# A change to a kernel

A Trainium2 kernel in raw Bass. Each change is traced through the code before it is run; then its result is given, and at the end why.

## The inputs

From the reference program:

~~~python
D_MODEL = 1024
BATCH = 1
SEQ = 1024
DEPTH = 1
HEAD_DIM = 64
Q_BLOCK = 128
EPS = 1e-6
A_HEADS = 8
A_W = A_HEADS * HEAD_DIM
B_HEADS = 8
B_W = B_HEADS * HEAD_DIM
B_Q_RANK = 256
B_KV_RANK = 128
IDX_HEADS = 8
IDX_DIM = 32
IDX_TOPK_MAX = 256
C_GROUPS = ((128, 1), (512, 4), (2048, 16))
C_HEADS_PER_GROUP = 4
C_HEADS = C_HEADS_PER_GROUP * len(C_GROUPS)
C_W = C_HEADS * HEAD_DIM
IN_WIDTHS = (A_W, A_W, A_W, A_HEADS, A_W,
             B_Q_RANK, B_KV_RANK, IDX_DIM, IDX_HEADS, B_W,
             C_W, C_W, C_W, C_W,
             D_MODEL, D_MODEL, D_MODEL)
D_IN = sum(IN_WIDTHS)
kernel_name = "hybrid_fox_dsa_dilated_gated"
F32 = jnp.float32
_drawn_inputs = setup_inputs
def setup_inputs(seed: int = 0) -> dict:
    key = jax.random.key(seed)
    ks = jax.random.split(key, 16)
    nrm = lambda k, shape, fan_in: jax.random.normal(k, shape, F32) * (fan_in ** -0.5)
    return {
        "x": jax.random.normal(ks[0], (BATCH, SEQ, D_MODEL), F32),
        "norm_g": 1.0 + 0.05 * jax.random.normal(ks[1], (DEPTH, D_MODEL), F32),
        "w_in": nrm(ks[2], (DEPTH, D_MODEL, D_IN), D_MODEL),
        "b_forget": 1.0 + 0.5 * jax.random.normal(ks[3], (DEPTH, A_HEADS), F32),
        "g_cq": 1.0 + 0.05 * jax.random.normal(ks[4], (DEPTH, B_Q_RANK), F32),
        "w_uq": nrm(ks[5], (DEPTH, B_Q_RANK, B_W), B_Q_RANK),
        "w_uq_idx": nrm(ks[6], (DEPTH, B_Q_RANK, IDX_HEADS * IDX_DIM), B_Q_RANK),
        "g_ckv": 1.0 + 0.05 * jax.random.normal(ks[7], (DEPTH, B_KV_RANK), F32),
        "w_ukv": nrm(ks[8], (DEPTH, B_KV_RANK, 2 * HEAD_DIM), B_KV_RANK),
        "w_a": nrm(ks[9], (DEPTH, A_W, D_MODEL), A_W),
        "w_b": nrm(ks[10], (DEPTH, B_W, D_MODEL), B_W),
        "w_c": nrm(ks[11], (DEPTH, C_W, D_MODEL), C_W),
        "w_o": nrm(ks[12], (DEPTH, D_MODEL, D_MODEL), D_MODEL),
        "final_g": 1.0 + 0.05 * jax.random.normal(ks[13], (D_MODEL,), F32),
    }
def setup_inputs(seed=0):
    import zlib
    import numpy as np
    out = dict(_drawn_inputs(seed))
    spreads = {}
    factors = {'g_ckv': 6.884}
    for name, (base, spread) in spreads.items():
        noise = np.random.default_rng([zlib.crc32(name.encode()), seed]).standard_normal(out[name].shape)
        drawn = base * np.exp(spread * noise) if base else spread * noise
        out[name] = __import__('jax').numpy.asarray(drawn.astype(out[name].dtype))
    for name, factor in factors.items():
        out[name] = (out[name] * factor).astype(out[name].dtype)
    return out
~~~

## The kernel

This version passes the check below. Parts that the changes do not touch are left out, as marked.

~~~python
from contextlib import ExitStack
import numpy as np
import concourse.bass as bass
from concourse import mybir
P = 128
D = 1024
T = 1024
KC = D // P
TB = T // P
HALF = 512
HD = 64
A_HEADS, B_HEADS, C_HEADS, IDX_HEADS = 8, 8, 12, 8
IDX_DIM = 32
TOPK = 256
ROUNDS = TOPK // 8
EPS = 1e-6
SCALE = HD ** -0.5
C_GROUPS = ((128, 1), (512, 4), (2048, 16))
NEG = -1e30
CAUSAL = -1e38
TAKEN = -3e38
SELECT_US = {"c": (0.9, 2.2), "c_merge": (2.0, 0.0), "a": (0.0, 3.2)}
WIDTHS = (("qa", 512), ("ka", 512), ("va", 512), ("fa", 8), ("za", 512), ("cq", 256), ("ckv", 128), ("kidx", 32),
          ("widx", 8), ("zb", 512), ("qc", 768), ("kc", 768), ("vc", 768), ("zc", 768), ("ga", D), ("gb", D), ("gc", D))
COL, at = {}, 0
for _n, _w in WIDTHS:
    COL[_n] = at
    at += _w
F32, F32R, BF16 = mybir.dt.float32, mybir.dt.float32r, mybir.dt.bfloat16
ALU = mybir.AluOpType
ACTF = mybir.ActivationFunctionType
RAW = 3
SPL = 3
PTS = {"a": 4, "b": 2, "c": 4}
LOW = 32
ROWS = LOW + C_HEADS
NCH = {"a": 4, "b": 4, "c": 6}
def c_slope(h):
    return float(np.float32(2.0 ** (-8.0 * (h + 1) / C_HEADS)))
def build_plan():
    plan, uses, blocks = [], [0] * 4, []
    count = {"ring": 0, "tp": 0, "hs": 0, "S": 0, "L": 0, "unit": 0, "z": 0, "bp": 0, "qk": 0}
    tiles, unit_of_tp, units_seen = {}, [], []
    def use(b):
        uses[b] += 1
        return b, uses[b] - 1
    def ring():
        count["ring"] += 1
        return use(2 + count["ring"] % 2)
    def nxt(name, n=1):
        count[name] += n
        return count[name] - n
    def step(kind, **kw):
        plan.append((kind, kw))
        return kw
    later, defer = [], [False]
    def flush_later():
        while later:
            later.pop(0)()
    def tile_pieces(kind, c, src, chunks=KC, **kw):
# ... lines 61 to 75 left out
        for base in range(0, chunks, 4):
# ... lines 77 to 87 left out
    def tile(*args, **kw):
        for _ in tile_pieces(*args, **kw):
            pass
    fill, owed = [], [0.0]
    def pump(pieces):
        owed[0] += pieces
        while owed[0] >= 1 and fill:
            owed[0] -= 1
            flush_later()
            try:
                next(fill[0])
            except StopIteration:
                fill.pop(0)
                owed[0] += 1
        if not fill:
            owed[0] = 0.0
    def flush():
        while fill:
            pump(1)
        flush_later()
    def softmax_run(units, before, rate):
        n = len(units)
        defer[0] = True
# ... lines 111 to 132 left out
                plan.append(("turn", x))
            flush_later()
        defer[0] = False
    def pair_run(units, before, rate):
        n = len(units)
        defer[0] = True
        for s in range(n + 1):
            for f in before.get(s, []):
                f()
            if s < n:
                x = units[s]
                x["slots"] = 2 if x["W"] > HALF else 1
                x.update(S=nxt("S", x["slots"]), L=nxt("L", 2), unit=nxt("unit"))
                units_seen.append(x)
                plan.append(("logits", x))
            if s:
                x = units[s - 1]
                parts = [(hh, c) for hh in range(2) for c in range(x["W"] // P)]
                x["groups"] = []
                for g0 in range(0, len(parts), 4):
                    x["groups"].append(dict(use=ring(), tp=nxt("tp"), parts=parts[g0:g0 + 4]))
                    unit_of_tp.append(x)
                plan.append(("turn", x))
            if s < n:
                plan.append(("exp", units[s]))
            pump(rate)
            flush_later()
            if s:
                x["pv"] = ring()
                plan.append(("pv", x))
            pump(rate)
            flush_later()
        defer[0] = False
    def attend(br, after):
        units, before = [], {}
        for ch in range(NCH[br]):
            def v_turns(ch=ch):
                flush()
                for half in range(2):
                    tiles["V" + br, ch, half] = ring()
                    step("v_turn", br=br, ch=ch, half=half, use=tiles["V" + br, ch, half])
                fill.extend(qkv(br, ch + 1) if ch + 1 < NCH[br] else after())
            at = len(units)
            before.setdefault(at, []).append(v_turns)
            if br == "a":
                def bcast(ch=ch):
                    for th in range(2):
                        for h in (2 * ch, 2 * ch + 1):
                            tiles["negc", h, th] = ring()
                            step("c_bcast", h=h, th=th, u=tiles["negc", h, th])
                before.setdefault(at, []).append(bcast)
            for b in range(TB):
                W = {0: P * min(b + 1, 2), 1: P * (b % 2 + 1), 2: P}[ch // 2] if br == "c" else P * (b + 1)
                units.append(dict(br=br, ch=ch, b=b, W=W))
        pair_run(units, before, 0.8)
        flush()
    def qkv(br, ch):
        return [tile_pieces(w + br, ch, "h") for w in "qkv"]
    def share_turns(br):
        for half in range(2):
            step("share_turn", br=br, half=half, use=ring(), hs=nxt("hs"))
# ... lines 194 to 225 left out
    def project(kind, c, th):
        step(kind, c=c, th=th, u=ring(), hs=nxt("hs"))
        low[kind, c] = count["hs"]
# ... lines 229 to 245 left out
        for half in range(2):
# ... lines 247 to 250 left out
    pump(1)
    share_turns("c")
    step("phase", name="c_merge")
    flush()
    step("phase", name="a")
    attend("a", lambda: [])
    step("phase", name="b")
    share_turns("a")
# ... lines 259 to 270 left out
    for half in range(2):
        for cc in range(KC):
# ... lines 273 to 275 left out
def hybrid_layer_kernel(nc, x, norm_g, w_in, b_forget, g_cq, w_uq, w_uq_idx, g_ckv, w_ukv, w_a, w_b, w_c, w_o, final_g,
                        out):
    plan, blocks, info = build_plan()
    tiles, units = info["tiles"], info["units"]
    with ExitStack() as ctx:
        def sb(name, shape, dt=F32, es=ctx):
            return es.enter_context(nc.sbuf_tensor(name, shape, dt))
        def psum(name, cols):
            return ctx.enter_context(nc.psum_tensor(name, [P, cols], F32))
        def sem(name):
            return ctx.enter_context(nc.semaphore(name))
# ... lines 287 to 305 left out
        top8 = sb("top8", [P, 8])
# ... lines 307 to 309 left out
        qs = sb("qs", [P, B_HEADS // 2])
        def at(kib, name, shape, dt=F32):
            with ExitStack() as es:
                if kib:
                    sb(name + "_below", [P, int(kib * 256)], F32, es)
                return sb(name, shape, dt, es)
# ... lines 316 to 328 left out
        Y = {"c": at(0, "yc", [P, 6, T]), "a": at(0, "ya", [P, 4, T]), "b": at(64, "yb", [P, 4, T])}
        Q = {"c": [at(k, f"qc{k}", [P, T]) for k in (24, 36)],
             "a": [at(k, f"qa{k}", [P, 2, T], F32R) for k in (80, 16)]}
        K = {"c": [at(k, f"kc{k}", [P, T]) for k in (28, 40)],
             "a": [at(k, f"ka{k}", [P, 2, T], F32R) for k in (88, 56)]}
        V = {"c": [at(k, f"vc{k}", [P, TB, P]) for k in (32, 44)], "a": [at(k, f"va{k}", [P, TB, P]) for k in (68, 24)],
             "b": at(96, "vb", [P, TB, HD], F32R)}
        VT = {"c": at(48, "vtc", [P, T]), "a": at(72, "vta", [P, T])}
        PR = {"c": at(52, "pc", [P, 2, 2 * P]), "a": at(28, "pa", [P, 2, T]), "b": at(32, "pb", [P, 2, T])}
        PT = {"c": at(54, "ptc", [P, 4, 4, P]), "a": at(36, "pta", [P, 4, 4, P]), "b": at(40, "ptb", [P, 2, 2, 4, P], F32R)}
        bmc = at(62, "bmc", [P, 2, 2 * P])
        negc, selA = at(44, "negc", [P, 2, T]), at(52, "selA", [ROWS, A_HEADS, P], F32R)
        khb, qb, srow = at(80, "khb", [P, 2, T], F32R), at(88, "qb", [P, 2, T], F32R), at(76, "srow", [P, T])
        statT, natS = at(24, "statT", [8, 3, T]), at(36, "natS", [P, TB, 3, 2, 4])
# ... lines 343 to 345 left out
        YH = {"c": at(0, "ych", [P, 6, T], F32R), "a": at(0, "yah", [P, 4, T], F32R), "b": at(64, "ybh", [P, 4, T], F32R)}
        YL = {"c": at(24, "ycl", [P, 6, T], F32R), "a": at(16, "yal", [P, 4, T], F32R), "b": at(0, "ybl", [P, 4, T], F32R)}
# ... lines 348 to 353 left out
        fg, junk_o = score[:, 0:D], score[:, D:2 * D]
        bank = [psum(f"bank{i}", HALF) for i in range(4)]
        slot = [psum(f"slot{i}", T) for i in range(2)]
        banks8 = [bank[0][:], bank[1][:], bank[2][:], bank[3][:], slot[0][:, 0:HALF], slot[0][:, HALF:T],
                  slot[1][:, 0:HALF], slot[1][:, HALF:T]]
        qb_dram = nc.dram_tensor("qb_scratch", [B_HEADS, P, T], F32R, kind="Internal").ap()
        kb_dram = nc.dram_tensor("kb_scratch", [P, 2, T], F32R, kind="Internal").ap()
        vb_dram = nc.dram_tensor("vb_scratch", [P, 2, TB, HD], F32R, kind="Internal").ap()
        m_dram = nc.dram_tensor("merged_scratch", [KC, P, T], F32, kind="Internal").ap()
# ... lines 363 to 369 left out
        bank_free = [sem(f"bank_free{i}") for i in range(4)]
        slot_full, slot_free, logit_ready = sem("slot_full"), sem("slot_free"), sem("logit_ready")
        high_ready, low_ready = sem("high_ready"), sem("low_ready")
        pool_consts, pool_causal, pool_srow = sem("pool_consts"), sem("pool_causal"), sem("pool_srow")
# ... lines 374 to 380 left out
        v_high, p_high = sem("v_high"), sem("p_high")
        kv_spilled, q_spilled = sem("kv_spilled"), sem("q_spilled")
        relu_used, score_done = sem("relu_used"), sem("score_done")
        bias_ready, sel_ready = sem("bias_ready"), sem("sel_ready")
        share_diff, share_exp, share_ready = sem("share_diff"), sem("share_exp"), sem("share_ready")
        z_tanh, z_mul, mixed = sem("z_tanh"), sem("z_mul"), sem("mixed")
        kv_in, qb_in = sem("kv_in"), [sem(f"qb_in{i}") for i in range(2)]
# ... lines 388 to 392 left out
        def full(eng, u):
            eng.wait_ge(bank_full[u[0]], u[1] + 1)
        def freed(eng, u):
            eng.wait_ge(bank_free[u[0]], u[1] + 1)
        def claim(pe, u):
            if u[1]:
                pe.wait_ge(bank_free[u[0]], u[1])
        def phase_end(eng, name, k):
            if name == "pool":
                eng.sem_inc(ended[name], 1)
            else:
                eng.drain().then_inc(ended[name], 1)
            if name != "pe":
                for other in ended:
                    if other != name:
                        eng.wait_ge(ended[other], k)
        def block_done(eng, n):
            if blocks[n]["last"]:
                full(eng, blocks[n]["done"])
            else:
                eng.wait_ge(w_used, sum(not b["last"] for b in blocks[:n + 1]))
        loads, arrived = [], [0] * RAW
        for n, b in enumerate(blocks):
            rows = slice(b.get("base", 0) * P, (b.get("base", 0) + b["nk"]) * P)
            kind, c = b["kind"], b["c"]
            def cols(w, col, width=P):
                return w[rows, col:col + width].rearrange("(k p) c -> p k c", p=P)
# ... lines 420 to 430 left out
        def v_tokens(br, ch, t, b):
            g = ch // 2 if br == "c" else 0
            if g == 1:
                return t.rearrange("q (x r) -> q r x", r=4)[:, b // 2, (b % 2) * P:(b % 2 + 1) * P]
            return t[:, b * P:(b + 1) * P]
        def score_of(i):
            o = P * i * (i + 1) // 2
            return score[:, o:o + P * (i + 1)]
        def heads(u):
            return (u["hh"],) if u["br"] == "b" else (0, 1)
        def logit_bias(u, hh):
            if u["br"] == "a":
                return negc[:, hh, 0:u["W"]]
            if u["br"] == "b":
                return score_of(u["b"])
            return bmc[:, hh, 0:P] if u["ch"] // 2 == 2 else bmc[:, hh, 2 * P - u["W"]:2 * P]
        def stats_of(u, hh):
            if u["br"] == "c":
                h4 = 2 * (u["ch"] % 2) + hh
                return stat[:, u["ch"] // 2, u["b"], 0, h4:h4 + 1], stat[:, u["ch"] // 2, u["b"], 1, h4:h4 + 1]
            k, h = logit_of(u, hh) % 8, 2 * u["ch"] + hh
            return nmax[:, k:k + 1], den[:, u["b"], h:h + 1]
        def logit_of(u, hh):
            return u["L"] if u["br"] == "b" else u["L"] + hh
        def slot_of(u, hh):
            if u["br"] == "b":
                return u["S"], slot[u["S"] % 2][:, 0:u["W"]]
            if u["slots"] == 2:
                return u["S"] + hh, slot[(u["S"] + hh) % 2][:, 0:u["W"]]
            return u["S"], slot[u["S"] % 2][:, hh * HALF:hh * HALF + u["W"]]
        def last_slot(u):
            return u["S"] + u.get("slots", 1) - 1
        steps = {}
        for kind, a in plan:
# ... lines 465 to 478 left out
        def turned_room(eng, grp):
            pts = PTS[info["unit_of_tp"][grp["tp"]]["br"]]
            if grp["tp"] >= pts:
                full(eng, info["unit_of_tp"][grp["tp"] - pts]["pv"])
# ... lines 483 to 509 left out
        def _(pool):
            g = nc.gpsimd
            chain = [0]
            def then(ins):
                chain[0] += 1
                ins.then_inc(pool_consts, 1)
                pool.wait_ge(pool_consts, chain[0])
# ... lines 517 to 538 left out
            def load_first_sums(branches):
                for c in range(2):
                    pool.wait_ge(m_stored[c], 16 * (KC // 2) * branches)
                    pool.dma_start(ms[:, c, :], m_dram[c]).then_inc(m_loaded[c], 16)
            k = 0
            for kind, a in plan:
                if kind == "phase":
                    k += 1
                    if a["name"] == "c":
                        pool.wait_ge(kv_spilled, 32)
                        pool.wait_ge(q_spilled, 32 * B_HEADS)
                        for i in range(2, TB):
                            pool.wait_ge(score_done, i - 1)
                            m = score_of(i)[:, P * i:P * (i + 1)]
                            g.affine_select(m, m, [[-1, P]], ALU.is_ge, CAUSAL, base=0,
                                            channel_multiplier=1).then_inc(pool_causal, 1)
                    if k > 1:
                        phase_end(pool, "pool", k - 1)
                    if a["name"] == "c":
                        g.iota(srow[:], [[1, T]], base=0, channel_multiplier=-1,
                               allow_small_or_imprecise_dtypes=True).then_inc(pool_srow, 1)
                    if a["name"] == "b":
                        pool.dma_start(khb[:], kb_dram).then_inc(kv_in, 16)
# ... lines 562 to 570 left out
                elif kind == "rms_sum" and a["name"] == "cq":
                    pool.wait_ge(pw_high, 1)
                    g.tensor_tensor(uq_hl[:, 1], uq_raw[:], uq_hl[:, 0].bitcast(F32), ALU.subtract).then_inc(pw_low, 1)
                    g.tensor_tensor(ix_hl[:, 1], ix_raw[:], ix_hl[:, 0].bitcast(F32), ALU.subtract).then_inc(pw_low, 1)
                    for r, s in ((0, 0), (1, 0), (2, 1)):
                        ins = g.tensor_tensor(ukv_hl[:, 1, r, :], ukv_raw[:, s, :], ukv_hl[:, 0, r, :].bitcast(F32),
# ... lines 577 to 619 left out
        def _(pe):
            def split_product(out_, wh, wl, mh, ml, start, stop):
                pe.matmul(out_, wh, mh, start=start, stop=False)
                pe.matmul(out_, wh, ml, start=False, stop=False)
                return pe.matmul(out_, wl, mh, start=False, stop=stop)
            k = 0
            for kind, a in plan:
# ... lines 627 to 702 left out
                elif kind == "i_dots":
# ... lines 704 to 708 left out
                    W = (a["i"] + 1) * P
# ... lines 710 to 851 left out
                    pe.matmul(bank[u[0]][:], s[:, 2 * a["c"]:2 * a["c"] + 2, :].rearrange("p h d -> p (h d)"),
                              shares[z][:, th * HALF:(th + 1) * HALF], start=True, stop=True).then_inc(bank_full[u[0]], 1)
                elif kind == "final":
                    for b in range(4):
                        pe.wait_ge(bank_free[b], a["uses"][b])
                    pe.wait_ge(slot_free, a["S"])
                    for half in range(2):
                        if half == 0:
# ... lines 860 to 862 left out
                        for cc, tb in order:
                            if half == 0 and tb == 0:
                                pe.wait_ge(m_low, cc + 1)
                                pe.wait_ge(w_low, a["first"] + cc + 1)
                            if half == 1 and cc == 0:
                                pe.wait_ge(o_free, tb + 1)
                                if tb == 0:
                                    pe.wait_ge(w_low, a["first"] + 2 * KC)
# ... lines 871 to 877 left out
        def _(act):
            A = nc.scalar.activation
            chain = [0]
            done = [0]
            def then(ins):
                chain[0] += 1
                ins.then_inc(act_chain, 1)
                act.wait_ge(act_chain, chain[0])
# ... lines 886 to 896 left out
                            block_done(act, n - SPL)
                        dst, src = w_hl[:, n % SPL, 0, 0:b["nk"], :], w_raw[:, n % RAW, 0:b["nk"], :]
                    A(dst, src, ACTF.Copy).then_inc(w_high, 1)
            k = 0
            for kind, a in plan:
                if kind == "phase":
                    k += 1
# ... lines 904 to 915 left out
                elif kind == "x_turn":
                    full(act, a["use"])
                    A(hs[:, 0, a["kc"], a["th"] * HALF:(a["th"] + 1) * HALF], bank[a["use"][0]][:], ACTF.Copy,
                      scale=gn[:, a["kc"]:a["kc"] + 1]).then_inc(high_ready, 1)
                elif kind == "block":
                    if a["th"] == 0:
                        split_high(min(a["n"] + SPL, info["first_wo"]))
                elif kind in ("cq", "ckv", "small"):
                    th = a["th"]
                    full(act, a["u"][th])
                    dst = small[:] if kind == "small" else c_raw[a["c"]][:]
                    A(dst[:, th * HALF:(th + 1) * HALF], bank[th][:], ACTF.Copy).then_inc(bank_free[th], 1)
                elif kind == "rms_sum":
                    for c in range(a["n"]):
# ... lines 930 to 993 left out
                elif kind == "i_dots":
# ... lines 995 to 997 left out
                    W = (a["i"] + 1) * P
# ... lines 999 to 1058 left out
                elif kind == "turn":
                    for grp in a["groups"]:
# ... lines 1061 to 1067 left out
                        else:
                            A(PT[a["br"]][:, grp["tp"] % 4, 0:n, :].rearrange("p c q -> p (c q)"), bank[b][:, 0:n * P],
                              ACTF.Copy).then_inc(bank_free[b], 1)
                elif kind == "pv":
                    br, ch, b = a["br"], a["ch"], a["b"]
# ... lines 1073 to 1080 left out
                    else:
                        y = v_tokens(br, ch, y, b)
                    A(y, src, ACTF.Copy).then_inc(bank_free[a["pv"][0]], 1)
                elif kind == "stat_turn":
                    full(act, a["use"])
                    g, half = a["g"], a["half"]
                    y, src = statT[:, g, :], bank[a["use"][0]][0:8, :]
# ... lines 1088 to 1092 left out
                    else:
                        y = y.rearrange("q (u c) -> q c u", c=16)[:, 8 * half:8 * half + 8, :]
                        src = src.rearrange("q (c u) -> q c u", c=8)
                    A(y, src, ACTF.Copy).then_inc(bank_free[a["use"][0]], 1)
                elif kind == "stat_back":
                    full(act, a["use"])
                    A(natS[:].rearrange("p i g a h -> p (i g a h)"), bank[a["use"][0]][:, 0:TB * 24],
                      ACTF.Copy).then_inc(bank_free[a["use"][0]], 1)
                    act.wait_ge(share_diff, 1)
                    A(eS[:], eS[:], ACTF.Exp).then_inc(share_exp, 1)
# ... lines 1103 to 1108 left out
                elif kind == "z":
                    br, c, th = a["br"], a["c"], a["th"]
                    full(act, a["u"][th])
                    if c:
                        act.wait_ge(low_ready, split_of[br, c - 1, th] + 1)
                    A(tm[:, 2 * th, :], bank[th][:], ACTF.Tanh, scale=0.5).then_inc(z_tanh, 1)
                elif kind == "z_split":
                    th = a["th"]
# ... lines 1117 to 1134 left out
                elif kind == "final":
                    for cc in range(KC):
                        if cc >= KC - 2:
                            A(hs[:, 0, cc, :], mT[:, cc, :], ACTF.Copy, scale=0.25).then_inc(m_high, 1)
                        split_high(a["first"] + cc + 1)
                    act.wait_ge(m_low, KC)
                    split_high(a["first"] + 2 * KC)
                    for b in range(TB):
                        act.wait_ge(res_ready, b + 1)
                        A(junk_o, xo[b], ACTF.Square, accum_out=ssq[:, b:b + 1]).then_inc(o_ssq, 1)
                        act.wait_ge(o_var, b + 1)
                        A(rstd[:, 1, b:b + 1], rstd[:, 0, b:b + 1], ACTF.Sqrt).then_inc(o_root, 1)
        @block.vector
        def _(dve):
# ... lines 1149 to 1151 left out
            def then(ins):
                chain[0] += 1
                ins.then_inc(dve_chain, 1)
                dve.wait_ge(dve_chain, chain[0])
            def split_low(upto):
                while done[0] < min(upto, len(blocks)):
                    n = done[0]
                    b = blocks[n]
                    done[0] += 1
                    dve.wait_ge(w_high, n + 1)
                    if b["kind"] == "wo":
                        hi, lo = wo_hl[b["half"]][:, 0, b["c"], :], wo_hl[b["half"]][:, 1, b["c"], :]
                        src = w_raw[:, n % RAW].rearrange("p k c -> p (k c)")
                    else:
                        hi, lo = w_hl[:, n % SPL, 0, 0:b["nk"], :], w_hl[:, n % SPL, 1, 0:b["nk"], :]
                        src = w_raw[:, n % RAW, 0:b["nk"], :]
                    v.tensor_tensor(lo, src, hi.bitcast(F32), ALU.subtract).then_inc(w_low, 1)
            rounds = [(i, r) for i in range(2, TB) for r in range(ROUNDS)]
            credit, at_round = [0.0], [0]
            def select(us):
                credit[0] += us
                while at_round[0] < len(rounds):
                    i, r = rounds[at_round[0]]
                    cost = 2 * P * (i + 1) / 960 + 0.2
                    if credit[0] < cost:
                        return
                    credit[0] -= cost
                    at_round[0] += 1
                    if r == 0:
                        dve.wait_ge(pool_causal, i - 1)
                    then(v.max(top8[:], score_of(i)))
                    then(v.match_replace(score_of(i), top8[:], score_of(i), TAKEN))
                    if r == ROUNDS - 1:
                        then(v.tensor_scalar(score_of(i), score_of(i), 0.66 * TAKEN, NEG, ALU.is_ge, ALU.mult))
                        dve.wait_ge(pool_srow, 1)
                        then(v.scalar_tensor_tensor(score_of(i), score_of(i), float(-P * i), srow[:, 0:P * (i + 1)],
                                                    ALU.add, ALU.add))
            def low_of(dst, src, hi):
                v.tensor_tensor(dst, src, hi.bitcast(F32), ALU.subtract).then_inc(low_ready, 1)
            def zero_rows(rows):
                v.tensor_scalar(rows[:].rearrange("p (i t) -> p i t", t=P), ident[0:ROWS, :].unsqueeze(1).to_broadcast(
                    [ROWS, TB, P]), 0.0, None, ALU.mult).then_inc(rows_zero, 1)
            def spread(to, heads):
                d = to.shape[2]
                then(v.tensor_copy(to[:], ident[0:ROWS, 0:heads].unsqueeze(2).to_broadcast([ROWS, heads, d])))
                v.tensor_copy(to[LOW:LOW + heads], ident[LOW:LOW + heads, LOW:LOW + heads].unsqueeze(2).to_broadcast(
                    [heads, heads, d])).then_inc(sel_ready, 1)
            def m_split_low(cc):
                dve.wait_ge(m_high, cc + 1)
                v.scalar_tensor_tensor(hs[:, 1, cc, :], mT[:, cc, :], 0.25, hs[:, 0, cc, :].bitcast(F32), ALU.mult,
                                       ALU.subtract).then_inc(m_low, 1)
            rate = (0.0, 0.0)
            k = 0
            for kind, a in plan:
                if kind == "phase":
                    k += 1
                    if a["name"] == "b":
                        select(1e9)
                    if k > 1:
                        phase_end(dve, "dve", k - 1)
                    if a["name"] == "x":
# ... lines 1213 to 1216 left out
                        for th in range(2):
                            hb = slice(4 * th, 4 * th + 4)
                            dve.wait_ge(ssq_ready, th + 1)
                            v.tensor_scalar(rstd[:, 0, hb], ssq[:, hb], 1.0 / D, EPS, ALU.mult, ALU.add).then_inc(var_ready, 1)
                            dve.wait_ge(root_ready, th + 1)
                            then(v.reciprocal(rstd[:, 2, hb], rstd[:, 1, hb]))
                            for i in range(4 * th, 4 * th + 4):
                                v.tensor_scalar(xn[:, i, :], xn[:, i, :], rstd[:, 2, i:i + 1], None,
                                                ALU.mult).then_inc(x_scaled, 1)
                        dve.wait_ge(consts_in, 64)
                    rate = SELECT_US.get(a["name"], (0.0, 0.0))
                    if a["name"] == "a":
                        spread(selA, A_HEADS)
                    if a["name"] == "c_stats":
# ... lines 1231 to 1234 left out
                elif kind == "x_turn":
# ... lines 1236 to 1238 left out
                    v.scalar_tensor_tensor(hs[:, 1, a["kc"], ts], bank[b][:], gn[:, a["kc"]:a["kc"] + 1],
                                           hs[:, 0, a["kc"], ts].bitcast(F32), ALU.mult,
                                           ALU.subtract).then_inc(bank_free[b], 1)
                    if a["hs"] == 2 * KC - 1:
                        for x_turn in steps["x_turn"]:
                            freed(dve, x_turn["use"])
                        dve.sem_inc(low_ready, 2 * KC)
                elif kind == "block":
                    if a["th"] == 0:
                        split_low(min(a["n"] + SPL, info["first_wo"]))
                    select(rate[0])
                elif kind == "rms_sum":
                    width = P * a["n"]
                    for th, u in enumerate(a["u"]):
                        full(dve, u)
                        v.tensor_scalar(c_tmp[:, 0, th * HALF:(th + 1) * HALF], bank[u[0]][:], 1.0 / width, EPS, ALU.mult,
                                        ALU.add).then_inc(rms_var, 1)
                    n0 = 2 * (a["name"] == "ckv")
                    dve.wait_ge(rms_root, n0 + 2)
# ... lines 1258 to 1261 left out
                elif kind == "rms_norm":
                    for c in range(a["n"]):
                        ch = a["first_chunk"] + c
                        v.scalar_tensor_tensor(c_raw[ch][:], c_raw[ch][:], gq[:, ch:ch + 1], c_tmp[:, 0, :], ALU.mult,
                                               ALU.mult).then_inc(rms_y, 1)
                    dve.wait_ge(rms_y, a["first_chunk"] + a["n"])
                    for c in range(a["n"]):
# ... lines 1269 to 1274 left out
                elif kind == "forget":
# ... lines 1276 to 1278 left out
                    v.tensor_tensor_scan(c_raw[0][0:A_HEADS, :], mn, c_tmp[0:A_HEADS, 0, :], 0.0, ALU.add,
                                         ALU.subtract).then_inc(cum_ready, 1)
                    dve.wait_ge(cum_high, 1)
                    v.tensor_tensor(rowsT[LOW:LOW + A_HEADS, :], c_raw[0][0:A_HEADS, :], rowsT[0:A_HEADS, :].bitcast(F32),
                                    ALU.subtract).then_inc(cum_low, 1)
                    dve.wait_ge(kidx_high, 1)
                    v.tensor_tensor(kidx_hl[64:128, :], small[64:128, :], kidx_hl[64:128, :].bitcast(F32),
# ... lines 1286 to 1322 left out
                elif kind == "i_dots":
# ... lines 1324 to 1326 left out
                    if a["h"] == 0:
                        v.tensor_scalar(score_of(i), relu_t[:, a["n"] % 2, 0:W], w, None, ALU.mult).then_inc(relu_used, 1)
                    else:
                        dve.wait_ge(relu_used, a["n"] - 5)
                        v.scalar_tensor_tensor(score_of(i), relu_t[:, a["n"] % 2, 0:W], w, score_of(i), ALU.mult,
                                               ALU.add).then_inc(relu_used, 1)
                    if a["h"] == IDX_HEADS - 1:
                        dve.wait_ge(relu_used, a["n"] + 1)
# ... lines 1335 to 1346 left out
                elif kind == "turn":
                    for grp in a["groups"] if a["br"] == "b" else []:
                        b, n = grp["use"][0], grp["nc"]
                        if a["br"] == "b":
                            dve.wait_ge(p_high, grp["bp"] + 1)
                            hi, lo = (PT["b"][:, grp["tp"] % 2, part, 0:n, :].rearrange("p c q -> p (c q)") for part in range(2))
                            v.tensor_tensor(lo, bank[b][:, 0:n * P], hi.bitcast(F32), ALU.subtract).then_inc(bank_free[b], 1)
                    select(rate[1])
                elif kind == "stat_back":
                    freed(dve, a["use"])
                    nm = [natS[:, :, g, 0, :] for g in range(3)]
# ... lines 1358 to 1382 left out
                elif kind == "z":
# ... lines 1384 to 1386 left out
                    dve.wait_ge(z_tanh, a["zn"] + 1)
                    v.scalar_tensor_tensor(z, z, 1.0, bank[th][:], ALU.add, ALU.mult).then_inc(bank_free[th], 1)
                    freed(dve, a["u"][th])
                    sh = a["share"]
# ... lines 1391 to 1438 left out
_INS = ["x", "norm_g", "w_in", "b_forget", "g_cq", "w_uq", "w_uq_idx", "g_ckv", "w_ukv", "w_a", "w_b", "w_c", "w_o",
        "final_g"]
_OUTS = [((1, T, D), "float32")]
def kernel(**inputs):
# ... lines 1443 to 1448 left out
    for name in _INS:
        a = _np.ascontiguousarray(inputs[name])
        arrays[f"in_{name}_dram"] = a
        args.append(nc.dram_tensor(f"in_{name}_dram", a.shape, _mybir.dt.from_np(a.dtype), kind="ExternalInput").ap())
    for i, (shape, dtype) in enumerate(_OUTS):
        dt = _mybir.dt.from_np(_np.dtype(dtype))
        args.append(nc.dram_tensor(f"out_{i}_dram", shape, dt, kind="ExternalOutput").ap())
# ... lines 1456 to 1459 left out
~~~

## The check

Each version is built for the chip and then run in the instruction-level simulator with its race detector on. The run must end, and the outputs must be finite and agree with the reference within bounds. A version can fail by a data race, a semaphore race, a deadlock, NaN or inf, wrong values, a read of memory that it has not written, or a refusal by the build. The simulator fills memory that was never written with NaN and refuses most reads of bytes that still belong to an earlier tile. The race detector takes semaphore waits and drains, with what follows from them, as order. Queue order serves between TensorE's matmuls and transposes, except in the row-tile case below; on another engine it does not order a compute instruction's write after an earlier compute instruction's read, whatever the distance. It also counts as data races, when nothing orders them, two engines on one PSUM bank and 32-partition quadrant, reads included; two matmuls from different row tiles of one tiling mode into one bank and quadrant; and two Pool instructions in which different Q7 cores both read or both write the same 16 partitions, the cores being counted from each operand's start partition. A wait on an engine's compute instruction covers its earlier compute instructions. Most reads of SBUF or PSUM bytes last written under another tensor's name are refused, padding included.

## Change 1, to the kernel above

~~~diff
--- before.py
+++ after.py
@@ -12,14 +12,13 @@
 A_HEADS, B_HEADS, C_HEADS, IDX_HEADS = 8, 8, 12, 8
 IDX_DIM = 32
 TOPK = 256
-ROUNDS = TOPK // 8
+PICKS = 6
+BY_ACT = (4, 5)
 EPS = 1e-6
 SCALE = HD ** -0.5
 C_GROUPS = ((128, 1), (512, 4), (2048, 16))
 NEG = -1e30
 CAUSAL = -1e38
-TAKEN = -3e38
-SELECT_US = {"c": (0.9, 2.2), "c_merge": (2.0, 0.0), "a": (0.0, 3.2)}
 WIDTHS = (("qa", 512), ("ka", 512), ("va", 512), ("fa", 8), ("za", 512), ("cq", 256), ("ckv", 128), ("kidx", 32),
           ("widx", 8), ("zb", 512), ("qc", 768), ("kc", 768), ("vc", 768), ("zc", 768), ("ga", D), ("gb", D), ("gc", D))
 COL, at = {}, 0
@@ -27,13 +26,14 @@
     COL[_n] = at
     at += _w
 F32, F32R, BF16 = mybir.dt.float32, mybir.dt.float32r, mybir.dt.bfloat16
+F16, I32, U8 = mybir.dt.float16, mybir.dt.int32, mybir.dt.uint8
 ALU = mybir.AluOpType
 ACTF = mybir.ActivationFunctionType
 RAW = 3
 SPL = 3
 PTS = {"a": 4, "b": 2, "c": 4}
 LOW = 32
-ROWS = LOW + C_HEADS
+ROWS = P
 NCH = {"a": 4, "b": 4, "c": 6}
 def c_slope(h):
     return float(np.float32(2.0 ** (-8.0 * (h + 1) / C_HEADS)))
@@ -133,6 +133,12 @@
                 plan.append(("turn", x))
             flush_later()
         defer[0] = False
+    picking = [("bit", n) for n in range(32)] + [("bound", 0), ("count", 0)]
+    picking += [(kind, i) for i in range(2, TB) for kind in ("ties", "mask")]
+    def pick():
+        if picking:
+            kind, n = picking.pop(0)
+            step(kind, n=n)
     def pair_run(units, before, rate):
         n = len(units)
         defer[0] = True
@@ -155,6 +161,8 @@
                 plan.append(("turn", x))
             if s < n:
                 plan.append(("exp", units[s]))
+                if units[s]["br"] == "c" and s % 3 == 2:
+                    pick()
             pump(rate)
             flush_later()
             if s:
@@ -251,7 +259,15 @@
     pump(1)
     share_turns("c")
     step("phase", name="c_merge")
+    pieces = 0
+    while fill:
+        pump(1)
+        pieces += 1
+        if pieces % 2 == 0:
+            pick()
     flush()
+    while picking:
+        pick()
     step("phase", name="a")
     attend("a", lambda: [])
     step("phase", name="b")
@@ -336,6 +352,10 @@
         VT = {"c": at(48, "vtc", [P, T]), "a": at(72, "vta", [P, T])}
         PR = {"c": at(52, "pc", [P, 2, 2 * P]), "a": at(28, "pa", [P, 2, T]), "b": at(32, "pb", [P, 2, T])}
         PT = {"c": at(54, "ptc", [P, 4, 4, P]), "a": at(36, "pta", [P, 4, 4, P]), "b": at(40, "ptb", [P, 2, 2, 4, P], F32R)}
+        idle_out, ties = at(96, "idle_out", [P, T], BF16), at(96, "ties", [P, T], F16)
+        idle_out8, state = at(71, "idle_out8", [P, 6 * P], U8), at(71.75, "state", [P, 10, PICKS], I32)
+        bits, cand, keep, pos, val, thr, over, above, carry, need = (state[:, i, :] for i in range(10))
+        pos, val, thr, over, need = (t.bitcast(F32) for t in (pos, val, thr, over, need))
         bmc = at(62, "bmc", [P, 2, 2 * P])
         negc, selA = at(44, "negc", [P, 2, T]), at(52, "selA", [ROWS, A_HEADS, P], F32R)
         khb, qb, srow = at(80, "khb", [P, 2, T], F32R), at(88, "qb", [P, 2, T], F32R), at(76, "srow", [P, T])
@@ -354,8 +374,8 @@
         fg, junk_o = score[:, 0:D], score[:, D:2 * D]
         bank = [psum(f"bank{i}", HALF) for i in range(4)]
         slot = [psum(f"slot{i}", T) for i in range(2)]
-        banks8 = [bank[0][:], bank[1][:], bank[2][:], bank[3][:], slot[0][:, 0:HALF], slot[0][:, HALF:T],
-                  slot[1][:, 0:HALF], slot[1][:, HALF:T]]
+        banks8 = [slot[0][:, 0:HALF], slot[0][:, HALF:T], slot[1][:, 0:HALF], slot[1][:, HALF:T],
+                  bank[2][:], bank[3][:], bank[0][:], bank[1][:]]
         qb_dram = nc.dram_tensor("qb_scratch", [B_HEADS, P, T], F32R, kind="Internal").ap()
         kb_dram = nc.dram_tensor("kb_scratch", [P, 2, T], F32R, kind="Internal").ap()
         vb_dram = nc.dram_tensor("vb_scratch", [P, 2, TB, HD], F32R, kind="Internal").ap()
@@ -381,6 +401,7 @@
         v_high, p_high = sem("v_high"), sem("p_high")
         kv_spilled, q_spilled = sem("kv_spilled"), sem("q_spilled")
         relu_used, score_done = sem("relu_used"), sem("score_done")
+        cand_ready, act_counted = sem("cand_ready"), sem("act_counted")
         bias_ready, sel_ready = sem("bias_ready"), sem("sel_ready")
         share_diff, share_exp, share_ready = sem("share_diff"), sem("share_exp"), sem("share_ready")
         z_tanh, z_mul, mixed = sem("z_tanh"), sem("z_mul"), sem("mixed")
@@ -555,7 +576,7 @@
                     if k > 1:
                         phase_end(pool, "pool", k - 1)
                     if a["name"] == "c":
-                        g.iota(srow[:], [[1, T]], base=0, channel_multiplier=-1,
+                        g.iota(srow[:], [[1, T]], base=P - T, channel_multiplier=-1,
                                allow_small_or_imprecise_dtypes=True).then_inc(pool_srow, 1)
                     if a["name"] == "b":
                         pool.dma_start(khb[:], kb_dram).then_inc(kv_in, 16)
@@ -852,8 +873,6 @@
                     pe.matmul(bank[u[0]][:], s[:, 2 * a["c"]:2 * a["c"] + 2, :].rearrange("p h d -> p (h d)"),
                               shares[z][:, th * HALF:(th + 1) * HALF], start=True, stop=True).then_inc(bank_full[u[0]], 1)
                 elif kind == "final":
-                    for b in range(4):
-                        pe.wait_ge(bank_free[b], a["uses"][b])
                     pe.wait_ge(slot_free, a["S"])
                     for half in range(2):
                         if half == 0:
@@ -864,6 +883,9 @@
                             if half == 0 and tb == 0:
                                 pe.wait_ge(m_low, cc + 1)
                                 pe.wait_ge(w_low, a["first"] + cc + 1)
+                            if half == 0 and cc == 0 and tb >= 4:
+                                b = (2, 3, 0, 1)[tb - 4]
+                                pe.wait_ge(bank_free[b], a["uses"][b])
                             if half == 1 and cc == 0:
                                 pe.wait_ge(o_free, tb + 1)
                                 if tb == 0:
@@ -897,7 +919,7 @@
                             block_done(act, n - SPL)
                         dst, src = w_hl[:, n % SPL, 0, 0:b["nk"], :], w_raw[:, n % RAW, 0:b["nk"], :]
                     A(dst, src, ACTF.Copy).then_inc(w_high, 1)
-            k = 0
+            k = counted = 0
             for kind, a in plan:
                 if kind == "phase":
                     k += 1
@@ -1081,6 +1103,14 @@
                     else:
                         y = v_tokens(br, ch, y, b)
                     A(y, src, ACTF.Copy).then_inc(bank_free[a["pv"][0]], 1)
+                elif kind == "bit":
+                    act.wait_ge(cand_ready, a["n"] + 1)
+                    for j in BY_ACT:
+                        W = P * (j + 3)
+                        A(idle_out[:, 0:W], score_of(j + 2), ACTF.Sign, bias=cand[:, j:j + 1].bitcast(F32), scale=-1.0,
+                          accum_out=val[:, j:j + 1]).then_inc(act_counted, 1)
+                        counted += 1
+                        act.wait_ge(act_counted, counted)
                 elif kind == "stat_turn":
                     full(act, a["use"])
                     g, half = a["g"], a["half"]
@@ -1166,26 +1196,29 @@
                         hi, lo = w_hl[:, n % SPL, 0, 0:b["nk"], :], w_hl[:, n % SPL, 1, 0:b["nk"], :]
                         src = w_raw[:, n % RAW, 0:b["nk"], :]
                     v.tensor_tensor(lo, src, hi.bitcast(F32), ALU.subtract).then_inc(w_low, 1)
-            rounds = [(i, r) for i in range(2, TB) for r in range(ROUNDS)]
-            credit, at_round = [0.0], [0]
-            def select(us):
-                credit[0] += us
-                while at_round[0] < len(rounds):
-                    i, r = rounds[at_round[0]]
-                    cost = 2 * P * (i + 1) / 960 + 0.2
-                    if credit[0] < cost:
-                        return
-                    credit[0] -= cost
-                    at_round[0] += 1
-                    if r == 0:
-                        dve.wait_ge(pool_causal, i - 1)
-                    then(v.max(top8[:], score_of(i)))
-                    then(v.match_replace(score_of(i), top8[:], score_of(i), TAKEN))
-                    if r == ROUNDS - 1:
-                        then(v.tensor_scalar(score_of(i), score_of(i), 0.66 * TAKEN, NEG, ALU.is_ge, ALU.mult))
-                        dve.wait_ge(pool_srow, 1)
-                        then(v.scalar_tensor_tensor(score_of(i), score_of(i), float(-P * i), srow[:, 0:P * (i + 1)],
-                                                    ALU.add, ALU.add))
+            def next_bit(n):
+                if n == 0:
+                    dve.wait_ge(pool_causal, PICKS)
+                    for j in range(PICKS):
+                        W = P * (j + 3)
+                        v.memset(thr[:, j:j + 1], float(W - 2 * TOPK + 1 if j in BY_ACT else W - TOPK))
+                    v.memset(cand, 0).then_inc(cand_ready, 1)
+                    return
+                dve.wait_ge(act_counted, len(BY_ACT) * n)
+                then(v.tensor_tensor(over, val, thr, ALU.subtract))
+                if n == 1:
+                    then(v.tensor_scalar(pos, over, 0.5, None, ALU.is_lt))
+                    then(v.tensor_scalar(keep, over, 0.5, None, ALU.is_ge))
+                    then(v.tensor_scalar(bits, keep, 31, None, ALU.logical_shift_left))
+                else:
+                    then(v.scalar_tensor_tensor(keep, over, 0.5, pos, ALU.is_lt, ALU.is_equal))
+                    then(v.copy_predicated(bits, keep, cand))
+                if n < 32:
+                    v.tensor_scalar(cand, bits, 1 << (31 - n), None, ALU.bitwise_or).then_inc(cand_ready, 1)
+            def count(j, op):
+                W = P * (j + 3)
+                return v.tensor_scalar(idle_out8[:, 0:W] if W <= 6 * P else idle_out[:, 0:W], score_of(j + 2),
+                                       cand[:, j:j + 1].bitcast(F32), None, op, ALU.add, accum_out=val[:, j:j + 1])
             def low_of(dst, src, hi):
                 v.tensor_tensor(dst, src, hi.bitcast(F32), ALU.subtract).then_inc(low_ready, 1)
             def zero_rows(rows):
@@ -1200,13 +1233,10 @@
                 dve.wait_ge(m_high, cc + 1)
                 v.scalar_tensor_tensor(hs[:, 1, cc, :], mT[:, cc, :], 0.25, hs[:, 0, cc, :].bitcast(F32), ALU.mult,
                                        ALU.subtract).then_inc(m_low, 1)
-            rate = (0.0, 0.0)
             k = 0
             for kind, a in plan:
                 if kind == "phase":
                     k += 1
-                    if a["name"] == "b":
-                        select(1e9)
                     if k > 1:
                         phase_end(dve, "dve", k - 1)
                     if a["name"] == "x":
@@ -1224,7 +1254,6 @@
                                 v.tensor_scalar(xn[:, i, :], xn[:, i, :], rstd[:, 2, i:i + 1], None,
                                                 ALU.mult).then_inc(x_scaled, 1)
                         dve.wait_ge(consts_in, 64)
-                    rate = SELECT_US.get(a["name"], (0.0, 0.0))
                     if a["name"] == "a":
                         spread(selA, A_HEADS)
                     if a["name"] == "c_stats":
@@ -1246,7 +1275,6 @@
                 elif kind == "block":
                     if a["th"] == 0:
                         split_low(min(a["n"] + SPL, info["first_wo"]))
-                    select(rate[0])
                 elif kind == "rms_sum":
                     width = P * a["n"]
                     for th, u in enumerate(a["u"]):
@@ -1351,7 +1379,51 @@
                             dve.wait_ge(p_high, grp["bp"] + 1)
                             hi, lo = (PT["b"][:, grp["tp"] % 2, part, 0:n, :].rearrange("p c q -> p (c q)") for part in range(2))
                             v.tensor_tensor(lo, bank[b][:, 0:n * P], hi.bitcast(F32), ALU.subtract).then_inc(bank_free[b], 1)
-                    select(rate[1])
+                elif kind == "bit":
+                    next_bit(a["n"])
+                    dve.wait_ge(cand_ready, a["n"] + 1)
+                    for j in range(PICKS):
+                        if j not in BY_ACT:
+                            then(count(j, ALU.is_lt))
+                elif kind == "bound":
+                    next_bit(32)
+                    then(v.tensor_scalar(above, bits, 0xFFFF, None, ALU.bitwise_and))
+                    then(v.tensor_scalar(above, above, 1.0, None, ALU.add))
+                    then(v.tensor_scalar(carry, above, 16, None, ALU.logical_shift_right))
+                    then(v.tensor_scalar(keep, bits, 16, None, ALU.logical_shift_right))
+                    then(v.tensor_tensor(carry, carry, keep, ALU.add))
+                    then(v.tensor_scalar(above, above, 0xFFFF, None, ALU.bitwise_and))
+                    then(v.scalar_tensor_tensor(above, carry, 16, above, ALU.logical_shift_left, ALU.bitwise_or))
+                    then(v.tensor_scalar(keep, bits, 31, None, ALU.logical_shift_right))
+                    v.tensor_copy(cand, bits)
+                    then(v.tensor_copy(carry, above))
+                    v.copy_predicated(cand, keep, above)
+                    then(v.copy_predicated(carry, keep, bits))
+                    for j in range(PICKS):
+                        then(count(j, ALU.is_gt))
+                elif kind == "count":
+                    own = slice(BY_ACT[0], BY_ACT[-1] + 1)
+                    then(v.tensor_scalar(keep[:, own], val[:, own], TOPK - 0.5, None, ALU.is_gt))
+                    then(v.copy_predicated(cand[:, own], keep[:, own], carry[:, own]))
+                    then(v.tensor_scalar(above, cand, 0x7F800000, None, ALU.bitwise_and))
+                    then(v.scalar_tensor_tensor(cand.bitcast(F32), above.bitcast(F32), 0.0, cand.bitcast(F32), ALU.is_gt,
+                                                ALU.mult))
+                    for j in range(PICKS):
+                        then(count(j, ALU.is_gt))
+                    then(v.tensor_scalar(need, val, -1.0, float(TOPK), ALU.mult, ALU.add))
+                elif kind == "ties":
+                    i, j, W = a["n"], a["n"] - 2, P * (a["n"] + 1)
+                    edge, t = cand[:, j:j + 1].bitcast(F32), ties[:, 0:W]
+                    then(v.tensor_scalar(t, score_of(i), edge, None, ALU.is_equal))
+                    then(v.tensor_tensor_scan(t, t, t, 0.0, ALU.add, ALU.max))
+                    then(v.tensor_scalar(t, t, need[:, j:j + 1], None, ALU.is_gt))
+                elif kind == "mask":
+                    i, j, W = a["n"], a["n"] - 2, P * (a["n"] + 1)
+                    edge, t = cand[:, j:j + 1].bitcast(F32), ties[:, 0:W]
+                    then(v.scalar_tensor_tensor(t, score_of(i), edge, t, ALU.is_equal, ALU.mult))
+                    then(v.scalar_tensor_tensor(score_of(i), score_of(i), edge, t, ALU.is_lt, ALU.add))
+                    dve.wait_ge(pool_srow, 1)
+                    then(v.scalar_tensor_tensor(score_of(i), score_of(i), NEG, srow[:, T - W:T], ALU.mult, ALU.add))
                 elif kind == "stat_back":
                     freed(dve, a["use"])
                     nm = [natS[:, :, g, 0, :] for g in range(3)]
~~~

### Trace

1. Hunks in order.
- Constants: `ROUNDS`, `TAKEN`, `SELECT_US` go; `PICKS = 6`, `BY_ACT = (4, 5)`, F16/I32/U8 come; `ROWS` goes from 44 to 128 (`selA`, `zero_rows`, `spread`).
- Plan: `picking` holds 32 `bit`, `bound`, `count`, 6 × (`ties`, `mask`), 46 steps; `pick()` runs in `pair_run` for "c" at `s % 3 == 2`, in `c_merge` every second piece, and the rest before phase a.
- SBUF: `idle_out` (BF16) and `ties` (F16) at 96 KiB, `idle_out8` at 71, `state` at 71.75.
- `banks8` reordered; semaphores `cand_ready`, `act_counted`; `srow` base `P - T`.
- PE `final`: the four `bank_free` waits move into the loop at `tb >= 4`.
- ACT `bit`: Sign with `accum_out=val`.
- DVE: `select` removed; `next_bit`, `count`, `bit`, `bound`, `count`, `ties`, `mask` added.

2. When the steps run. Branch c has 6 × 8 = 48 units, so `s` = 2, 5, …, 47 gives 16 picks, bits 0 to 15. The other 30 fall in `c_merge`. PE, ACT, DVE and Pool all walk one plan.

3. Space. `idle_out` and `ties` are 2048 bytes, 96 to 98 KiB, the same as `V["b"]` (8 × 64 × 4 = 2048). `idle_out8` is 768 bytes, 71 to 71.75 KiB; `state` is 240 bytes, ending below 72 KiB. These overlap `va68` (phase a) and `yb` (phase b). Does anything of c or c_merge live at 71 to 72 or 96 to 98? The printed c buffers end with `bmc` at 64 and `srow` lies at 76 to 80; the buffers of lines 316 to 328, 343 to 345 and 348 to 353 are left out. `qkv("a", 0)` placement in the left-out plan is also not printed.

4. Semaphore counts. `pool_causal` reaches 6 (i = 2..7), and `next_bit(0)` waits for `PICKS` = 6; the removed `select` waits on `pool_causal` and `pool_srow` reappear there and in `mask`. `cand_ready` is 1 after n = 0 and n + 1 after bit n, up to 32; both engines wait for n + 1. `act_counted` is 2 per bit; `next_bit(n)` waits for 2n, and `bound` for 64 = 2 × 32. Between the two, ACT waits only on DVE's earlier `next_bit(n)`, DVE only on ACT's bit n − 1, an earlier plan step. No cycle forms.

5. Orders inside a bit. DVE rewrites `cand` after `act_counted >= 2n`, so ACT's bias reads are complete, and after its own `then(count(...))`. ACT's write of `val[:, 4:6]` follows `cand_ready >= n + 1`, which covers the earlier `over = val - thr` read. The `thr` memsets precede the `cand` memset whose increment DVE waits on. During bits DVE's counts have W = 384..768, so they use `idle_out8`, and ACT alone writes `idle_out`, chained by `act_counted`. `val` is fully written at bit 0 (columns 0..3 by DVE, 4..5 by ACT) before `next_bit(1)` reads it. This part is ordered.

6. `bound`, the unchained lines. `v.tensor_copy(cand, bits)` is followed by `then(v.tensor_copy(carry, above))`, whose wait covers it; `carry`'s earlier reader, the `scalar_tensor_tensor`, was chained. `v.copy_predicated(cand, keep, above)` is covered by the next `then`, which writes `carry` and reads `keep`, `bits`, none written by the unchained one. ACT's last read of `cand` is behind the wait for 64. For j = 4, 5 the count writes `idle_out` (W = 896, 1024) after that same wait, so no hazard remains.

7. Aliased names. `ties` is written by `is_equal` over `0:W` before the scan reads it; `idle_out` is never read and its last write, in `count`, is chained. `V["b"]` and `va68` are filled after `phase_end` drains, by lines partly left out. `srow` is written by iota under its name in phase c.

8. Values. For DVE columns `over = count(score < cand) - (W - 256)`. With cand = 0, `pos = over <= 0` means the threshold is non-negative; otherwise `bits` gets bit 31. For positives a bit is kept while `over <= 0`, ending at the 256th largest value. For negatives a bit is kept while `over > 0`, ending one magnitude step short, and `bound` adds 1 through 16-bit halves (sums at most 65536, exact in fp32). For ACT, `val = lt - gt`, `thr = W - 511`; without ties `over = 2·lt - 2W + 511`, and `over <= 0` means `lt <= W - 256`, as on DVE. With cand equal to the 256th value, gt = 255, lt = W − 256, `over = 0`: kept. Ties and any other Sign(0) are left to the `count` step with `carry`. Candidate `0x40000000` followed by bit 29 and lower never reaches the infinity pattern while scores are moderate; causal −1e38 entries number at most 127 with W − 127 ≥ 257, so the negative search stays finite. In `ties`, the scan `max(state + t, t)` is a running count, at most 1024, exact in F16. `mask` yields 1 for dropped keys, times `NEG`. `srow[p, T-W+c] = c - p - P·i`, equal to the old `srow - P*i`.

9. Operand legality. `tensor_scalar` lines use either one bitwise op or arithmetic ops. `scalar_tensor_tensor(above, carry, 16, above, logical_shift_left, bitwise_or)` is all bitwise; the Trainium skill, "DVE: scalar operands, raw-bit mode, write accounting and state across instructions", describes shifts and OR as exact on raw lanes and says accumulator reads reject int32; `val` is bitcast to F32. For n = 1 the immediate is `1 << 30`, in range. `keep` is I32 as predicate. `count` writes U8 or BF16 with an fp32 accumulator; whether the builder accepts that, and the F16 scan, the Trainium skill does not say. All inputs start at partition 0.

10. `ROWS = 128`. `zero_rows` reads `ident[0:128]` and clears all rows; `spread` fills `to[:]` from `ident[0:128, 0:heads]`, zero beyond row `heads`, then rows 32.. after a `then`. The extra rows contribute 0 × 0, provided the left-out `rowsT` uses `ROWS`; those lines are not printed.

11. `final`. `banks8[0:4]` are the slots, behind `slot_free`. tb = 4, 5, 6, 7 map to banks 2, 3, 0, 1, matching `(2, 3, 0, 1)[tb - 4]`, and the wait sits at `cc == 0`, the first write of each tb. `order` and the reader of `banks8` are left out; the reader indexes the list.

12. Weighing. No printed line gives a certain fault. The possible ones, in order met: a build refusal of the new DVE forms (U8 output with accumulator, F16 scan), then an overlap of `state` or `idle_out8` with an unprinted c or c_merge buffer, then tie handling. The riskiest printed access is DVE's rewrite of `cand` against ACT's bias read, closed by `dve.wait_ge(act_counted, len(BY_ACT) * n)`. The forecast is a pass.

Verdict before the run: it passes the check (chance of passing: 62 in 100).

### Result

The version passed the check.

## Why change 1 passed

A near version failed with a data race:

~~~text
RaceCondition: Single-core race (core 0)
WRITE(idle_out8) without proper synchronization with prior op WRITE(idle_out8) which is DVE instruction #154, but this WRITE is only synchronized with DVE instructions through #153.
Prior Instruction I-14072 : DVE TensorScalarPtr wait:S[cand_ready]>=1 out=[dt.uint8@idle_out8_set:[[768, 128], [1, 384]], dt.float32@state_set+24:[[60, 128], [1, 1]]] in=[dt.float32@score_set+384:[[4608, 128], [1, 384]], dt.float32@state_set+6:[[60, 128], [1, 1]]] op0=AluOpType.is_lt reverse0=False op1=AluOpType.add reverse1=False apply_transpose=False is_tensor_scalar_addr=False is_scalar_tensor_tensor=False is_tensor_tensor_scan=False negate_second_output=False 
[cut]
~~~

From that version to this one (the hunks that bear on the fault; one other is left out):

~~~diff
--- before.py
+++ after.py
@@ -920,5 +920,5 @@
                         dst, src = w_hl[:, n % SPL, 0, 0:b["nk"], :], w_raw[:, n % RAW, 0:b["nk"], :]
                     A(dst, src, ACTF.Copy).then_inc(w_high, 1)
-            k = 0
+            k = counted = 0
             for kind, a in plan:
                 if kind == "phase":
@@ -1108,7 +1108,8 @@
                     for j in BY_ACT:
                         W = P * (j + 3)
-                        ins = A(idle_out[:, 0:W], score_of(j + 2), ACTF.Sign, bias=cand[:, j:j + 1].bitcast(F32), scale=-1.0,
-                                accum_out=val[:, j:j + 1])
-                    ins.then_inc(act_counted, 1)
+                        A(idle_out[:, 0:W], score_of(j + 2), ACTF.Sign, bias=cand[:, j:j + 1].bitcast(F32), scale=-1.0,
+                          accum_out=val[:, j:j + 1]).then_inc(act_counted, 1)
+                        counted += 1
+                        act.wait_ge(act_counted, counted)
                 elif kind == "stat_turn":
                     full(act, a["use"])
@@ -1204,6 +1205,5 @@
                     v.memset(cand, 0).then_inc(cand_ready, 1)
                     return
-                dve.wait_ge(act_counted, n)
-                dve.wait_ge(dve_counted, n)
+                dve.wait_ge(act_counted, len(BY_ACT) * n)
                 then(v.tensor_tensor(over, val, thr, ALU.subtract))
                 if n == 1:
@@ -1385,6 +1385,5 @@
                     for j in range(PICKS):
                         if j not in BY_ACT:
-                            ins = count(j, ALU.is_lt)
-                    ins.then_inc(dve_counted, 1)
+                            then(count(j, ALU.is_lt))
                 elif kind == "bound":
                     next_bit(32)
@@ -1402,6 +1401,5 @@
                     then(v.copy_predicated(carry, keep, bits))
                     for j in range(PICKS):
-                        ins = count(j, ALU.is_gt)
-                    then(ins)
+                        then(count(j, ALU.is_gt))
                 elif kind == "count":
                     own = slice(BY_ACT[0], BY_ACT[-1] + 1)
@@ -1412,6 +1410,5 @@
                                                 ALU.mult))
                     for j in range(PICKS):
-                        ins = count(j, ALU.is_gt)
-                    then(ins)
+                        then(count(j, ALU.is_gt))
                     then(v.tensor_scalar(need, val, -1.0, float(TOPK), ALU.mult, ALU.add))
                 elif kind == "ties":
~~~

The change makes several instructions on one engine write the same throwaway output. `count(j, op)` sends j = 0..3 (W = 384, 512, 640, 768) into `idle_out8[:, 0:W]` and j = 4, 5 into `idle_out`; ACT's Sign writes `idle_out[:, 0:W]` for both j in `BY_ACT`. Nobody reads these bytes, but the ranges overlap.

The rule comes from the check's terms and the message: a DVE write needs a semaphore wait or an explicit drain after an earlier DVE write of the same bytes, and queue order does not count. In the near version the `bit` loop ran `ins = count(j, ALU.is_lt)` four times with one increment at the end. The prior instruction, I-14072, is bit 0, j = 0: it waits on `cand_ready>=1`, is 384 columns wide and reads `score_set+384`, the offset of `score_of(2)`. The second write is cut from the message; it is likely j = 1.

This version closes that pair with `then(count(j, ALU.is_lt))`, which waits on `dve_chain` after each count. `bound` and `count` use `then(count(j, ALU.is_gt))` inside their loops. ACT waits with `act.wait_ge(act_counted, counted)` after each Sign, so the semaphore grows by 2 per bit, matched by `len(BY_ACT) * n`. Races at those other places in the near version: not run. Both racing writes are discarded and their accumulators are distinct columns of `val`, so no harm on a chip is shown.

The trace in hindsight. Step 5 decided it: it placed DVE's counts on `idle_out8` under `then(count(...))` and ACT's `idle_out` writes under `act_counted`. It did not pose the repeated writes of `idle_out8` as a question, and step 12 named the `cand` rewrite as riskiest. Step 8 is right at "causal −1e38 entries number at most 127 with W − 127 ≥ 257, so the negative search stays finite": W − 127 ≥ 257 holds, and so does the bound; recounted, 384 − 127 = 257, so the step stands. Steps 3, 7, 10 and 11 rested on left-out lines. The result settles, in the build and simulator, the U8 output with accumulator, the F16 scan, the overlaps and the ties on these inputs.

To carry over. When a loop issues several accumulating instructions on one engine other than TensorE into a shared throwaway output, check that each write is ordered after the previous one by a wait or an explicit drain, even though nothing reads that output. If an increment moves inside the loop, recount every wait on that semaphore.
